# A change to a kernel

A Trainium2 kernel in Tile for eight cores. Each change is traced through the code before it is run; then its result is given, and at the end why.

## The inputs

From the reference program:

~~~python
D_MODEL = 2048
BATCH = 1
SEQ = 512
DEPTH = 1
HEAD_DIM = 128
ROPE_THETA = 10000.0
BLOCK = 128
A_PATTERNS = ((128, 1), (512, 4), (2048, 16))
A_HEADS_PER_GROUP = 4
A_GROUPS = len(A_PATTERNS)
A_HEADS = A_HEADS_PER_GROUP * A_GROUPS
A_QKV = A_HEADS * HEAD_DIM
A_OUT = A_HEADS_PER_GROUP * HEAD_DIM
B_Q_HEADS = 8
B_KV_HEADS = 2
B_GROUP = B_Q_HEADS // B_KV_HEADS
B_WINDOW = 128
B_Q = B_Q_HEADS * HEAD_DIM
B_KV = B_KV_HEADS * HEAD_DIM
IN_COLS = 3 * A_QKV + B_Q + 2 * B_KV + 2 * D_MODEL
PEER_HEADS = 8
PEER_QDIM = 256
PEER_HALF = PEER_QDIM // 2
N_KEYS = 128
N_EXPERTS = N_KEYS * N_KEYS
PEER_TOPK = 16
PEER_CHUNK = 128
PLE_DIM = 256
LN_EPS = 1e-5
DN_ALPHA = (2 * DEPTH) ** 0.25
DN_BETA = (8 * DEPTH) ** -0.25
kernel_name = "hybrid_dilated_swa_peer_deepnorm"
_drawn_inputs = setup_float32
def setup_float32(seed: int = 0) -> dict:
    key = jax.random.key(0)
    ks = jax.random.split(key, 18)
    f = jnp.float32
    def nrm(k, shape, scale):
        return jax.random.normal(k, shape, f) * scale
    return {
        "x": nrm(ks[0], (BATCH, SEQ, D_MODEL), 1.0),
        "p": nrm(ks[1], (DEPTH, BATCH, SEQ, PLE_DIM), 1.0),
        "w_in": nrm(ks[2], (DEPTH, D_MODEL, IN_COLS), D_MODEL ** -0.5),
        "sinks": nrm(ks[3], (DEPTH, B_Q_HEADS), 0.5),
        "w_branch_a": nrm(ks[4], (DEPTH, A_OUT, D_MODEL), A_OUT ** -0.5),
        "w_branch_b": nrm(ks[5], (DEPTH, B_Q, D_MODEL), B_Q ** -0.5),
        "w_out": nrm(ks[6], (DEPTH, D_MODEL, D_MODEL), DN_BETA * D_MODEL ** -0.5),
        "ln1_g": 1.0 + nrm(ks[7], (DEPTH, D_MODEL), 0.02),
        "ln1_b": nrm(ks[8], (DEPTH, D_MODEL), 0.02),
        "peer_wq": nrm(ks[9], (DEPTH, D_MODEL, PEER_HEADS * PEER_QDIM), D_MODEL ** -0.5),
        "peer_subkeys": nrm(ks[10], (DEPTH, PEER_HEADS, 2, N_KEYS, PEER_HALF), PEER_HALF ** -0.5),
        "peer_u": nrm(ks[11], (DEPTH, N_EXPERTS, D_MODEL), D_MODEL ** -0.5),
        "peer_v": nrm(ks[12], (DEPTH, N_EXPERTS, D_MODEL), DN_BETA * PEER_HEADS ** -0.5),
        "ple_gate": nrm(ks[13], (DEPTH, D_MODEL, D_MODEL), D_MODEL ** -0.5),
        "ple_proj": nrm(ks[14], (DEPTH, PLE_DIM, D_MODEL), DN_BETA * PLE_DIM ** -0.5),
        "ln2_g": 1.0 + nrm(ks[15], (DEPTH, D_MODEL), 0.02),
        "ln2_b": nrm(ks[16], (DEPTH, D_MODEL), 0.02),
    }
def setup_float32(seed=0):
    import zlib
    import numpy as np
    out = dict(_drawn_inputs(seed))
    spreads = {}
    factors = {'sinks': 8.0, 'ln2_g': 2.748, 'ln2_b': 2.901}
    for name, (base, spread) in spreads.items():
        noise = np.random.default_rng([zlib.crc32(name.encode()), seed]).standard_normal(out[name].shape)
        drawn = base * np.exp(spread * noise) if base else spread * noise
        out[name] = __import__('jax').numpy.asarray(drawn.astype(out[name].dtype))
    for name, factor in factors.items():
        out[name] = (out[name] * factor).astype(out[name].dtype)
    return out
def setup_inputs():
    return {k: jnp.asarray(v).astype(jnp.bfloat16) for k, v in setup_float32(0).items()}
~~~

## The kernel

This version passes the check below. Parts that the changes do not touch are left out, as marked.

~~~python
import numpy as np
import concourse.bass as bass
import concourse.tile as tile
from concourse import mybir
from concourse.kernels.custom_comms import mesh
BF = mybir.dt.bfloat16
F32 = mybir.dt.float32
U32 = mybir.dt.uint32
ALU = mybir.AluOpType
ACTF = mybir.ActivationFunctionType
AX = mybir.AxisListType
RG = [list(range(8))]
# ... lines 13 to 29 left out
def _tables():
    inv = 1.0 / (10000.0 ** (np.arange(0, 128, 2, dtype=np.float32) / np.float32(128)))
    tau = np.arange(512)
    nat = 2 * (tau % 256) + tau // 256
    ang = nat.astype(np.float32)[None, :] * inv.astype(np.float32)[:, None]
    c, s = np.cos(ang), np.sin(ang)
    rope = np.stack([np.concatenate([c, c], 0), np.concatenate([s, -s], 0)]).astype(np.float32)
    i = np.arange(128)
    blk = np.arange(128)
    off = 2 * (blk % 64) + blk // 64
# ... lines 40 to 46 stand in the diff
        g1o, g2o = dd % 2 == 0, dd % 8 == 0
        ok = [g0(0), g0(1), g1d, g2d, g0(-1), g0(0), g0(1), g1o, g1d, g2o, g2d]
        ma[p] = np.where(np.concatenate(ok, 1), 0.0, NEG)
    dq = off[:, None] - off[None, :]
    mb = np.where(np.concatenate([(dq + 128 >= 0) & (dq + 128 <= 127), (dq >= 0)], 1), 0.0, NEG)
# ... lines 52 to 58 stand in the diff
    import ml_dtypes
# ... lines 60 to 66 stand in the diff
    pid = nc.partition_id()
    par = pid % 2
    slot = pid // 2
    kvh = pid // 4
    x_d = ins["x"][0]
# ... lines 72 to 85 stand in the diff
                    nc.scalar.mul(out, in_, scale)
            else:
                if scale is None:
                    nc.vector.tensor_copy(out, in_)
# ... lines 90 to 96 stand in the diff
            return ps.tile([128, 8, 128], BF, name="auxt", tag="aux", bufs=2)
        def utr():
            return ps.tile([128, 8, 128], BF, name="utr", tag="utr", bufs=2)
        def b4(shape, dt, name):
            return blk.tile(shape, dt, name=name, tag="blk")
        def t8(shape, dt, name):
            return b8.tile(shape, dt, name=name, tag="b8")
        def sm2(shape, dt, name):
            return wk.tile(shape, dt, name=name, tag="t2", bufs=5)
        def a2a(out, in_):
            mesh.tile_mesh_alltoall_device(tc, out, in_, replica_groups=RG)
        def ag(out, in_):
            mesh.tile_mesh_allgather_device(tc, out, in_, "R p f -> S p R f", replica_groups=RG)
        with tc.manual_schedule(engines={mybir.EngineType.PE}):
            clock = [0.0]
            later = []
            def after(delay, cost, fn):
                later.append((clock[0] + delay, len(later), cost, fn))
            def due(limit):
                while True:
# ... lines 117 to 123 left out
            def pe(cost, fn, arrive=0.0):
                due(max(clock[0], arrive))
                clock[0] = max(clock[0], arrive)
                fn()
                clock[0] += cost
            fillers = []
            def fill():
                while any(e is not None for e in later):
                    nxt = min(e[0] for e in later if e is not None)
                    if nxt <= clock[0] or not fillers:
                        due(max(nxt, clock[0]))
                    else:
# ... lines 136 to 154 stand in the diff
                for h in range(2):
                    t = b4([128, 8, 256], BF, "wpair")
# ... lines 157 to 165 stand in the diff
            nc.scalar.dma_start(out=snk_b[:], in_=ins["sinks"][0:1, :].to_broadcast([128, 1]))
            ma = b4([128, 1408], BF, "ma")
            nc.scalar.dma_start(out=ma[:], in_=ma_d[bass.ds(par, 1), :, :].rearrange("a p t -> p (a t)"))
# ... lines 169 to 183 stand in the diff
                nc.sync.dma_start(out=lnr[n * 16:(n + 1) * 16, :], in_=ins[nm][0].rearrange("(c p) -> c p", p=128))
            wba = wk.tile([128, 4, 256], BF, name="wba", tag="ra")
            nc.sync.dma_start(out=wba[:], in_=ins["w_branch_a"][0].rearrange("(k p) c -> p k c", p=128))
            wbb = b4([128, 8, 256], BF, "wbb")
            nc.sync.dma_start(out=wbb[:], in_=ins["w_branch_b"][0].rearrange("(k p) c -> p k c", p=128))
            wo = []
            for k in range(2):
                t = b4([128, 2048], BF, "wo")
                nc.sync.dma_start(out=t[:], in_=ins["w_out"][0][k * 128:(k + 1) * 128, :])
                wo.append(t)
            xT = [t8([128, 8, 512], BF, "xT") for _ in range(2)]
            def x_block(tb):
                for h in range(2):
                    t = utr()
                    for k in range(8):
                        nc.tensor.transpose(t[:, k, :], xr[tb][:, (h * 8 + k) * 128:(h * 8 + k + 1) * 128], ident)
                    ov = xT[h][:].rearrange("p k (a m) -> p k a m", a=2)[:, :, :, tb * 64:(tb + 1) * 64]
                    evac(ov, t[:].rearrange("p k (m a) -> p k a m", a=2))
# ... lines 202 to 277 stand in the diff
                if kind == "b":
                    nc.scalar.activation(mx[:, 3:4], snk[:, 1:2], ACTF.Exp, bias=mx[:, 1:2])
                    nc.vector.tensor_tensor(mx[:, 2:3], mx[:, 2:3], mx[:, 3:4], ALU.add)
                nc.vector.reciprocal(mx[:, 2:3], mx[:, 2:3])
                def second():
                    t = auxt()
                    for m in range(n):
                        nc.tensor.transpose(t[:, m, :], pb[:, m * 128:(m + 1) * 128], ident)
                    pt = sm2([128, 7, 128], BF, "pt")
                    evac(pt[:, 0:n, :], t[:, 0:n, :])
                    def third():
                        o = aux()
                        for m in range(n):
                            nc.tensor.matmul(o[:, 0:128], pt[:, m, :], pieces[m][2], start=m == 0, stop=m == n - 1)
                        ob = wk.tile([128, 128], BF, name="ob", tag="ob")
                        nc.vector.tensor_scalar(ob[:], o[:, 0:128], mx[:, 2:3], None, ALU.mult)
                        def fourth():
                            t2 = auxt()
                            nc.tensor.transpose(t2[:, 0, :], ob[:], ident)
                            nc.scalar.copy(dst, t2[:, 0, :] if kind == "a" else t2[:, 0, :].rearrange("p (a m) -> p a m", a=2))
                            if done is not None:
                                done()
                        after(0.6 + n * 0.07, 0.07, fourth)
                    after(0.6 + n * 0.18, n * 0.07, third)
                after(1.2 + n * 0.35, n * 0.07, second)
            osA = cst.tile([128, 256], BF, name="osA")
            osB = cst.tile([128, 512], BF, name="osB")
            orA = b4([128, 8, 256], BF, "orA")
            orB = t8([128, 8, 512], BF, "orB")
            ob_v = osB[:].rearrange("p (a m) -> p a m", a=2)
# ... lines 308 to 336 stand in the diff
                st = [0]
                def part():
                    for k in range(st[0], st[0] + 4):
                        nc.tensor.matmul(q[:], gw[n](k, c), xall(k), start=k == 0, stop=k == 15)
                    st[0] += 4
                    if st[0] == 16:
                        nc.scalar.activation(sg[:, n * 2 + c, :], q[:], ACTF.Tanh, scale=0.5)
# ... lines 344 to 357 left out
            def tables():
# ... lines 359 to 362 left out
                for c in range(2):
                    nc.tensor.transpose(t[:, c, :], sk[:, c, :], ident)
                nc.scalar.copy(skT[:], t[:, 0:2, :])
            def p_table():
                t = utr()
                for tb in range(4):
                    for h in range(2):
                        nc.tensor.transpose(t[:, h * 4 + tb, :], pr[:, tb, h * 128:(h + 1) * 128], ident)
                for c in range(2):
# ... lines 372 to 396 stand in the diff
                    for c in range(16):
                        nc.tensor.matmul(st[:, 0:2 * n], ones, cat[:, c, :, :], start=c == 0, stop=c == 15)
                    mv = wk.tile([128, 3, n], F32, name="mv", tag="mv")
                    nc.vector.tensor_copy(mv[:, 0:2, :], st[:, 0:2 * n].rearrange("p (a t) -> p a t", a=2))
                    nc.vector.tensor_tensor(mv[:, 2, :], mv[:, 0, :], mv[:, 0, :], ALU.mult)
                    nc.vector.scalar_tensor_tensor(mv[:, 1, :], mv[:, 1, :], 1e-5, mv[:, 2, :], ALU.add, ALU.subtract)
                    nc.scalar.activation(mv[:, 1, :], mv[:, 1, :], ACTF.Sqrt)
                    nc.vector.reciprocal(mv[:, 1, :], mv[:, 1, :])
                    shp = [128, 16, n]
                    nc.vector.tensor_tensor(y, y, mv[:, 0:1, :].to_broadcast(shp), ALU.subtract)
                    nc.vector.tensor_tensor(y, y, mv[:, 1:2, :].to_broadcast(shp), ALU.mult)
# ... lines 408 to 414 stand in the diff
            sgv = sg[:].rearrange("p n (r t) -> p n r t", r=8)
            def branch(h, c, mg):
                hs = slice(h * 32, (h + 1) * 32)
                y = mm()
                for i in range(8):
                    nc.tensor.matmul(y[:, 256:512], wbb[:, i, c * 128:(c + 1) * 128],
                                     orB[:, i, :].rearrange("p (r t) -> p r t", r=8)[:, :, hs], start=i == 0, stop=i == 7)
                for j in range(4):
                    nc.tensor.matmul(y[:, 0:256], wba[:, j, c * 128:(c + 1) * 128], oA[:, j, :, hs], start=j == 0, stop=j == 3)
                m1 = wk.tile([128, 2, 256], BF, name="m1", tag="m1")
# ... lines 425 to 435 left out
            def mixed(h, mr):
                hs = slice(h * 32, (h + 1) * 32)
                q = aux()
                for r in range(8):
                    nc.tensor.matmul(q[:], ident, mr[:, r, :], start=r == 0, stop=r == 7)
                y = h1f[:, :, hs]
                nc.vector.scalar_tensor_tensor(y, xm[:, :, hs], ALPHA, q[:].rearrange("p (c t) -> p c t", c=16), ALU.mult, ALU.add)
                h1s = wk.tile([128, 16, 32], BF, name="h1s", tag="h1s", bufs=1)
                def cont():
# ... lines 445 to 451 stand in the diff
            tv = cst.tile([128, 4, 2, 16], F32, name="tv")
            ti = cst.tile([128, 4, 2, 16], U32, name="ti")
            bv = cst.tile([128, 4, 16], F32, name="bv")
            bi = cst.tile([128, 4, 16], U32, name="bi")
            gs = cst.tile([128, 4, 2], F32, name="gs")
            pk = cst.tile([128, 4, 3, 16], BF, name="pk")
            ksend = cst.tile([16, 3, 512], BF, name="ksend")
# ... lines 459 to 466 left out
            def queries(h):
                qT = sm2([128, 2, 256], BF, "qT")
                q = mm()
                for c in range(2):
                    for k in range(16):
                        nc.tensor.matmul(q[:, c * 256:(c + 1) * 256], wq(k, c), hk(h, k), start=k == 0, stop=k == 15)
                nc.scalar.copy(qT[:], q[:].rearrange("p (c t) -> p c t", c=2))
                after(4.2 + 1.0, 0.3, lambda: scores(h, qT))
            def scores(h, qT):
# ... lines 476 to 507 left out
                eq = wk.tile([128, 2, 32, 16], F32, name="eq", tag="w4", bufs=3)
                for c in range(2):
                    nc.vector.tensor_tensor(eq[:, c], abf[:, c, :].unsqueeze(2).to_broadcast([128, 32, 16]),
                                            iota16.unsqueeze(1).to_broadcast([128, 32, 16]), ALU.is_equal)
                    eqv = eq[:, c].rearrange("p (b k) a -> p b k a", b=2)
                    nc.vector.tensor_tensor(eqv, eqv, tif[:, :, c, :].unsqueeze(2).to_broadcast([128, 2, 16, 16]), ALU.mult)
# ... lines 514 to 520 stand in the diff
                    for c in range(3):
                        nc.tensor.transpose(t[0:16, c * 2 + tl, :], pk[:, h * 2 + tl, c, :], ident)
                nc.vector.tensor_copy(ksend[:, :, h * 256:(h + 1) * 256], t[0:16, 0:6, :].rearrange("p (c b) t -> p c (b t)", c=3))
                kr = wk.tile([128, 3, 32], BF, name="kr", tag="kr")
# ... lines 525 to 531 stand in the diff
                    nc.vector.tensor_tensor(oh[:, c], kr[:, c:c + 1, t0:t0 + 8].to_broadcast([128, 128, 8]), iota8, ALU.is_equal)
                nc.vector.tensor_tensor(oh[:, 0], oh[:, 0], kr[:, 2:3, t0:t0 + 8].to_broadcast([128, 128, 8]), ALU.mult)
                for e in range(2):
                    q = aux()
# ... lines 536 to 542 stand in the diff
                    gr[h] = g
                    for fn in on_gate[h]:
                        fn()
            def embed(c, pls):
                q = mm()
# ... lines 548 to 559 left out
            def embed_add(h, pls):
                plr = sm2([128, 8, 64], BF, "plr")
                a2a(plr[:], pls[h][:].rearrange("p s c t -> p s (c t)"))
                v = h1f[:, :, h * 32:(h + 1) * 32]
                nc.vector.scalar_tensor_tensor(v, v, 2.0 * ALPHA, plr[:].rearrange("p s (c t) -> p (s c) t", c=2), ALU.mult, ALU.add)
            on_gate = [[], []]
            def weigh(h, ec, gl):
# ... lines 567 to 574 stand in the diff
                        nc.tensor.matmul(q[:, h * 256:(h + 1) * 256], uts[ec][:, k, :], hk(h, k), start=k == 0, stop=k == 15)
                gl = wk.tile([128, 512], BF, name="gl", tag="gl", bufs=10)
                nc.scalar.activation(gl[:], q[:], ACTF.Gelu)
                for h in range(2):
                    if gr[h] is None:
                        on_gate[h].append(lambda h=h: weigh(h, ec, gl))
                    else:
                        weigh(h, ec, gl)
            for h in range(2):
                mg = wk.tile([128, 2, 256], BF, name="mg", tag="mg")
                ms = t8([128, 8, 16, 32], BF, "ms")
                mr = t8([128, 8, 512], BF, "mr")
                if h == 0:
                    fill()
                for c in range(2):
                    pe(1.6, lambda c=c: branch(h, c, mg))
                pe(1.1, fillers.pop(0)[1])
# ... lines 592 to 598 stand in the diff
            while hT[1] is None:
                nxt = min(e[0] for e in later if e is not None)
                if fillers and nxt > clock[0]:
                    cost, fn = fillers.pop(0)
                    fn()
# ... lines 604 to 610 stand in the diff
            pls = [wk.tile([128, 8, 2, 32], BF, name="pls", tag="m1") for _ in range(2)]
            due(max(hready, clock[0]))
            for c in range(2):
# ... lines 614 to 626 stand in the diff
                q = mm()
                for ci in range(4):
                    c = c4 * 4 + ci
                    for ec in range(16):
                        nc.tensor.matmul(q[:, ci * 128:(ci + 1) * 128], vt[ec][:, c * 128:(c + 1) * 128],
                                         gr[b // 2][:, :, ec, bs], start=ec == 0, stop=ec == 15)
                evac(snd[:, :, c4 * 4:(c4 + 1) * 4, :], q[:].rearrange("p (c s i) -> p s c i", c=4, s=8))
            def finish_block(b, rcv):
                q = aux()
                for r in range(8):
                    nc.tensor.matmul(q[:, 0:256], ident, rcv[:, r, :], start=r == 0, stop=r == 7)
                y2 = wk.tile([128, 16, 16], F32, name="y2", tag="mg")
                nc.vector.scalar_tensor_tensor(y2[:], h1f[:, :, b * 16:(b + 1) * 16], 0.5, q[:, 0:256].rearrange("p (c i) -> p c i", c=16), ALU.mult, ALU.add)
                h2 = wk.tile([128, 16, 16], BF, name="h2", tag="h2")
# ... lines 641 to 647 stand in the diff
                fo = wk.tile([128, 2048], BF, name="fo", tag="w4", bufs=3)
                for h in range(2):
                    t = utr()
                    for c in range(8):
                        nc.tensor.transpose(t[:, c, :], frv[:, :, h * 8 + c], ident)
                    evac(fo[:, h * 1024:(h + 1) * 1024], t[:].rearrange("p c d -> p (c d)"))
                nc.sync.dma_start(out=o_v[b, 0], in_=fo[0:64, :])
                nc.scalar.dma_start(out=o_v[b, 1], in_=fo[64:128, :])
            for b in range(4):
                snd = wk.tile([128, 8, 16, 16], BF, name="snd", tag="w4", bufs=3)
                for c4 in range(4):
# ... lines 659 to 663 stand in the diff
~~~

## The check

Each version is built for the chip and then run in the instruction-level simulator with its race detector on. The run must end, and the outputs must be finite and agree with the reference within bounds. A version can fail by a data race, a semaphore race, a deadlock, NaN or inf, wrong values, a read of memory that it has not written, or a refusal by the build. The simulator fills memory that was never written with NaN and refuses most reads of bytes that still belong to an earlier tile. Tile gives a tile its slot at its first write; tiles of one tag take their slots in the order in which the code first writes them, while other ready work may be reordered; a deadlock over slots is found when the kernel is built.

## Change 1, to the kernel above

~~~diff
--- before.py
+++ after.py
@@ -40,7 +40,7 @@
     ma = np.zeros((2, 128, 1408), np.float32)
     for p in range(2):
         def g0(rel):
-            d = (2 * i + p)[:, None] - (128 * rel + off)[None, :]
+            d = (2 * i + p)[:, None] - (128 * rel + 2 * (blk % 64) + np.where(blk < 64, p, 1 - p))[None, :]
             return (d >= 0) & (d <= 128)
         dd = i[:, None] - i[None, :]
         g1d, g2d = (dd >= 0) & (dd % 2 == 0), (dd >= 0) & (dd % 8 == 0)
@@ -52,7 +52,7 @@
     ident = np.eye(128, dtype=np.float32)
     swap = np.roll(ident, 64, axis=0)
     ones = np.full((128, 128), 1.0 / 2048, np.float32)
-    iota = np.tile(np.repeat(np.arange(128, dtype=np.float32), 8)[None, :], (128, 1))
+    iota = np.tile(np.arange(128, dtype=np.float32)[None, :], (128, 1))
     return rope, ma, mb.astype(np.float32), np.concatenate([ident, swap, ones, iota], 1)
 def kernel(tc, ins, outs):
     from contextlib import ExitStack
@@ -60,7 +60,7 @@
     nc = tc.nc
     bf = ml_dtypes.bfloat16
     rope_np, ma_np, mb_np, c_np = _tables()
-    rope_d = nc.inline_tensor(rope_np, name="rope_tab")
+    rope_d = nc.inline_tensor(rope_np.astype(bf), name="rope_tab")
     ma_d = nc.inline_tensor(ma_np.astype(bf), name="mask_a")
     mb_d = nc.inline_tensor(mb_np.astype(bf), name="mask_b")
     c_d = nc.inline_tensor(c_np.astype(bf), name="consts")
@@ -72,14 +72,14 @@
     w_d = ins["w_in"][0]
     with ExitStack() as es:
         cst = es.enter_context(tc.tile_pool(name="cst", bufs=1))
-        blk = es.enter_context(tc.tile_pool(name="blk", bufs=19))
+        blk = es.enter_context(tc.tile_pool(name="blk", bufs=21))
         b8 = es.enter_context(tc.tile_pool(name="b8", bufs=6))
         wk = es.enter_context(tc.tile_pool(name="wk", bufs=2))
         ps = es.enter_context(tc.tile_pool(name="ps", bufs=2, space=bass.MemoryType.PSUM))
         flip = [0]
-        def evac(out, in_, scale=None):
+        def evac(out, in_, scale=None, act=False):
             flip[0] += 1
-            if flip[0] % 2:
+            if act or flip[0] % 2:
                 if scale is None:
                     nc.scalar.copy(out, in_)
                 else:
@@ -90,7 +90,7 @@
                 else:
                     nc.vector.tensor_scalar(out, in_, scale, None, ALU.mult)
         def mm():
-            return ps.tile([128, 512], F32, name="mm", tag="mm", bufs=2)
+            return ps.tile([128, 512], F32, name="mm", tag="mm", bufs=4)
         def aux():
             return ps.tile([128, 512], F32, name="aux", tag="aux", bufs=2)
         def auxt():
@@ -136,19 +136,26 @@
                         cost, fn = fillers.pop(0)
                         fn()
                         clock[0] += cost
-            cc = cst.tile([128, 1408], BF, name="cc")
+            cc = cst.tile([128, 512], BF, name="cc")
             nc.scalar.dma_start(out=cc[:], in_=c_d[:, :])
-            ident, swap, ones = (cc[:, i * 128:(i + 1) * 128] for i in range(3))
-            iota8 = cc[:, 384:1408].rearrange("p (i t) -> p i t", t=8)
+            ident, swap, ones, iota = (cc[:, i * 128:(i + 1) * 128] for i in range(4))
             xr = []
             for tb in range(4):
                 t = b4([128, 2048], BF, "xr")
                 nc.sync.dma_start(out=t[:], in_=x_d[tb * 128:(tb + 1) * 128, :])
                 xr.append(t)
+            wqd = []
+            v = w_d[:, bass.ds(pid * 512, 512)].rearrange("(k p) c -> p k c", p=128)
+            for h in range(4):
+                t = b4([128, 4, 512], BF, "wqd")
+                nc.sync.dma_start(out=t[:], in_=v[:, h * 4:(h + 1) * 4, :])
+                wqd.append(t)
             def load_mat(col):
                 t = b4([128, 16, 128], BF, "wm")
                 nc.sync.dma_start(out=t[:], in_=w_d[:, bass.ds(col, 128)].rearrange("(k p) c -> p k c", p=128))
                 return t
+            w_sn = load_mat(4096 + pid * 128 + kvh * 1024)
+            w_qB = load_mat(4608 + pid * 128)
             def load_pair(dram):
                 res = []
                 v = dram.rearrange("(k p) c -> p k c", p=128)
@@ -157,9 +164,10 @@
                     nc.sync.dma_start(out=t[:], in_=v[:, h * 8:(h + 1) * 8, :])
                     res.append(t)
                 return lambda k, c: res[k // 8][:, k % 8, c * 128:(c + 1) * 128]
-            rp = t8([128, 2, 768], F32, "rp")
+            rp = b4([128, 2, 1024], BF, "rp")
             nc.scalar.dma_start(out=rp[:, :, 0:512], in_=rope_d[:, :, :].rearrange("a p t -> p a t"))
             nc.scalar.dma_start(out=rp[:, :, 512:768], in_=rope_d[:, :, bass.ds(par * 256, 256)].rearrange("a p t -> p a t"))
+            nc.scalar.dma_start(out=rp[:, :, 768:1024], in_=rope_d[:, :, bass.ds(256 - par * 256, 256)].rearrange("a p t -> p a t"))
             mb = cst.tile([128, 256], BF, name="mb")
             nc.scalar.dma_start(out=mb[:], in_=mb_d[:, :])
             snk_b = cst.tile([128, 1], BF, name="snk_b")
@@ -169,15 +177,6 @@
             snk = cst.tile([128, 2], F32, name="snk")
             nc.vector.tensor_scalar(snk[:, 0:1], snk_b[:], 1.0 / SCALE, None, ALU.mult)
             nc.vector.tensor_copy(snk[:, 1:2], snk_b[:])
-            wm = {}
-            order = [("kB", 5632 + kvh * 128), ("vB", 5888 + kvh * 128), ("qB", 4608 + pid * 128)]
-            for g in range(3):
-                col = g * 512 + slot * 128
-                order += [(f"kA{g}", 1536 + col), (f"vA{g}", 3072 + col), (f"qA{g}", col)]
-            arrive = {}
-            for i, (nm, col) in enumerate(order):
-                wm[nm] = load_mat(col)
-                arrive[nm] = 12.0 + 3.25 * i
             gw = [load_pair(w_d[:, bass.ds(6144 + n * 2048 + pid * 256, 256)]) for n in range(2)]
             lnr = cst.tile([64, 128], BF, name="lnr")
             for n, nm in enumerate(("ln1_g", "ln1_b", "ln2_g", "ln2_b")):
@@ -202,76 +201,110 @@
             for tb in range(4):
                 pe(1.1, lambda tb=tb: x_block(tb), 4.5 + 1.7 * tb)
             xm = cst.tile([128, 16, 64], BF, name="xm")
-            xo = t8([128, 16, 256], BF, "xo")
-            for h in range(2):
-                nc.vector.tensor_copy(xo[:, h * 8:(h + 1) * 8, :], xT[h][:, :, bass.ds(par * 256, 256)])
             for h in range(2):
                 nc.vector.tensor_copy(xm[:, h * 8:(h + 1) * 8, :], xT[h][:, :, bass.ds(pid * 64, 64)])
+            iot = cst.tile([128, 128, 8], BF, name="iot")
+            nc.vector.tensor_copy(iot[:], iota.unsqueeze(2).to_broadcast([128, 128, 8]))
+            iota8 = iot[:]
             def xall(k):
                 return xT[k // 8][:, k % 8, :]
-            def to_blocks(dst, src):
-                nc.scalar.copy(dst.rearrange("p (b a m) -> p a b m", b=4, a=2), src.rearrange("p (a b m) -> p a b m", b=4, a=2))
-            def project(w, own):
-                n = 256 if own else 512
+            zs = t8([128, 8, 512], BF, "zs")
+            zr = t8([128, 8, 512], BF, "zr")
+            zsn = cst.tile([128, 512], BF, name="zsn")
+            zrn = t8([128, 8, 512], BF, "zrn")
+            def quad(j):
                 q = mm()
                 for k in range(16):
-                    nc.tensor.matmul(q[:, 0:n], w[:, k, :], xo[:, k, :] if own else xall(k), start=k == 0, stop=k == 15)
-                return q
-            def roped(nm, own):
-                n = 256 if own else 512
-                tab = rp[:, :, 512:768] if own else rp[:, :, 0:512]
-                o = cst.tile([128, n], BF, name=nm)
-                def first():
-                    q = project(wm[nm], own)
-                    a = wk.tile([128, 2, 512], BF, name="ra", tag="ra")
-                    nc.vector.tensor_tensor(a[:, 0, 0:n], q[:, 0:n], tab[:, 0, :], ALU.mult)
-                    nc.vector.tensor_tensor(a[:, 1, 0:n], q[:, 0:n], tab[:, 1, :], ALU.mult)
-                    def second():
+                    nc.tensor.matmul(q[:], wqd[k // 4][:, k % 4, j * 128:(j + 1) * 128], xall(k), start=k == 0, stop=k == 15)
+                nc.scalar.copy(zs[:, 2 * j, :], q[:])
+                nc.vector.tensor_copy(zs[:, 2 * j + 1, 0:256], q[:, 256:512])
+                nc.vector.tensor_copy(zs[:, 2 * j + 1, 256:512], q[:, 0:256])
+            def single(w, dst):
+                q = mm()
+                for k in range(16):
+                    nc.tensor.matmul(q[:], w[:, k, :], xall(k), start=k == 0, stop=k == 15)
+                nc.scalar.copy(dst, q[:])
+            zq = cst.tile([128, 512], BF, name="zq")
+            for j in range(4):
+                pe(4.2, lambda j=j: quad(j), 11.0 + 2.0 * j)
+            a2a(zr[:], zs[:])
+            pe(4.2, lambda: single(w_sn, zsn[:]), 19.0)
+            ag(zrn[:], zsn[:])
+            pe(4.2, lambda: single(w_qB, zq[:]), 22.0)
+            def blocks(ap):
+                return ap.rearrange("p (b a m) -> p a b m", b=4, a=2)
+            def halves(ap):
+                return ap.rearrange("p (a b m) -> p a b m", a=2, b=4)
+            def roped(src, tab, dst, in_blocks):
+                n, w = src.shape[1], src.shape[2]
+                a = wk.tile([128, 2, 768], BF, name="ra", tag="ra")
+                for e in range(2):
+                    nc.vector.tensor_tensor(a[:, e, 0:n * w].rearrange("p (n w) -> p n w", n=n), src,
+                                            tab[:, e:e + 1, :].to_broadcast([128, n, w]), ALU.mult)
+                def second():
+                    for c0 in range(0, n * w, 512):
+                        m = min(512, n * w - c0)
                         r = aux()
-                        nc.tensor.matmul(r[:, 0:n], ident, a[:, 0, 0:n], start=True, stop=False)
-                        nc.tensor.matmul(r[:, 0:n], swap, a[:, 1, 0:n], start=False, stop=True)
-                        if own:
-                            nc.scalar.copy(o[:], r[:, 0:n])
+                        nc.tensor.matmul(r[:, 0:m], ident, a[:, 0, c0:c0 + m], start=True, stop=False)
+                        nc.tensor.matmul(r[:, 0:m], swap, a[:, 1, c0:c0 + m], start=False, stop=True)
+                        if in_blocks:
+                            nc.scalar.copy(blocks(dst), halves(r[:]))
                         else:
-                            to_blocks(o[:], r[:])
-                    after(n * 0.0082 + 1.6, n * 0.001, second)
-                pe(n * 0.0082, first, arrive[nm])
-                return o
-            def values(nm, own):
-                nb = 2 if own else 4
-                o = cst.tile([128, nb, 128], BF, name=nm)
-                if own:
-                    def first():
-                        q = mm()
-                        for b in range(nb):
-                            for k in range(16):
-                                nc.tensor.matmul(q[:, b * 128:(b + 1) * 128], xo[:, k, b * 128:(b + 1) * 128], wm[nm][:, k, :], start=k == 0, stop=k == 15)
-                        nc.scalar.copy(o[:], q[:, 0:nb * 128].rearrange("p (b c) -> p b c", b=nb))
-                    pe(2.1, first, arrive[nm])
-                    return o
-                def first():
-                    q = project(wm[nm], False)
-                    v_ = sm2([128, 512], BF, "v_")
-                    to_blocks(v_[:], q[:])
-                    def second():
-                        t = auxt()
-                        for b in range(4):
-                            nc.tensor.transpose(t[:, b, :], v_[:, b * 128:(b + 1) * 128], ident)
-                        nc.scalar.copy(o[:], t[:, 0:4, :])
-                    after(4.2 + 1.0, 0.3, second)
-                pe(4.2, first, arrive[nm])
-                return o
+                            nc.scalar.copy(dst[:, c0:c0 + m], r[:, 0:m])
+                after(1.3, n * w * 0.001, second)
+            def tokens_major(src, n, o):
+                t = auxt()
+                for b in range(n):
+                    nc.tensor.transpose(t[:, b, :], src[:, b * 128:(b + 1) * 128], ident)
+                nc.scalar.copy(o[:], t[:, 0:n, :])
+            tab_t, tab_o, tab_ox = rp[:, :, 0:512], rp[:, :, 512:768], rp[:, :, 512:1024]
+            qB = cst.tile([128, 512], BF, name="qB")
+            kB = cst.tile([128, 512], BF, name="kB")
+            vB = cst.tile([128, 4, 128], BF, name="vB")
+            qAt = cst.tile([128, 768], BF, name="qAt")
+            kA0 = cst.tile([128, 512], BF, name="kA0")
+            kA12 = cst.tile([128, 512], BF, name="kA12")
+            vA0 = cst.tile([128, 4, 128], BF, name="vA0")
+            vA1 = cst.tile([128, 2, 128], BF, name="vA1")
+            vA2 = cst.tile([128, 2, 128], BF, name="vA2")
+            zf = zrn[:].rearrange("p r t -> p (r t)")
+            def consume_a():
+                roped(zr[:, 3:4, :], tab_ox, kA0[:], True)
+                roped(zr[:, 0:3, 0:256], tab_o, qAt[:], False)
+                roped(zr[:, 4:6, 0:256], tab_o, kA12[:], False)
+                v_ = sm2([128, 512], BF, "v_")
+                nc.vector.tensor_copy(blocks(v_[:]), halves(zr[:, 6, :]))
+                after(1.5, 0.3, lambda: tokens_major(v_[:], 4, vA0))
+                after(0.5, 0.15, lambda: tokens_major(zr[:, 7, 0:256], 2, vA1))
+            def consume_b():
+                roped(zq[:].unsqueeze(1), tab_t, qB[:], True)
+                kz = sm2([128, 512], BF, "kz")
+                nc.vector.tensor_copy(kz[:], zf[:, bass.ds(2048 + kvh * 512, 512)])
+                roped(kz[:].unsqueeze(1), tab_t, kB[:], True)
+                v_ = sm2([128, 512], BF, "v_")
+                vz = sm2([128, 512], BF, "vz")
+                nc.vector.tensor_copy(vz[:], zf[:, bass.ds(3072 + kvh * 512, 512)])
+                nc.vector.tensor_copy(blocks(v_[:]), halves(vz[:]))
+                after(2.5, 0.3, lambda: tokens_major(v_[:], 4, vB))
+                v2 = sm2([128, 256], BF, "v2")
+                nc.vector.tensor_copy(v2[:], zf[:, bass.ds(pid * 256, 256)])
+                after(2.5, 0.15, lambda: tokens_major(v2[:], 2, vA2))
             def nat(t, b):
                 return t[:, b * 128:(b + 1) * 128]
             def attend(kind, pieces, mask, init, dst, done=None):
                 n = len(pieces)
                 w = n * 128
-                s = ps.tile([128, 1024], F32, name="s", tag="s", bufs=1)
-                for m, (ql, kr, _) in enumerate(pieces):
-                    nc.tensor.matmul(s[:, m * 128:(m + 1) * 128], ql, kr, start=True, stop=True)
                 sm = wk.tile([128, 896], F32, name="sm", tag="w4", bufs=3)
-                mx = wk.tile([128, 4], F32, name="mx", tag="mx")
-                nc.vector.tensor_tensor_reduce(sm[:, 0:w], s[:, 0:w], mask, 1.0, init, ALU.add, ALU.max, mx[:, 0:1])
+                mx = wk.tile([128, 5], F32, name="mx", tag="mx")
+                for c0 in range(0, n, 4):
+                    s = mm()
+                    m1 = min(n, c0 + 4)
+                    for m in range(c0, m1):
+                        nc.tensor.matmul(s[:, (m - c0) * 128:(m - c0 + 1) * 128], pieces[m][0], pieces[m][1], start=True, stop=True)
+                    last = m1 == n
+                    sl = slice(c0 * 128, m1 * 128)
+                    nc.vector.tensor_tensor_reduce(sm[:, sl], s[:, 0:(m1 - c0) * 128], mask[:, sl], 1.0, init if c0 == 0 else mx[:, 4:5],
+                                                   ALU.add, ALU.max, mx[:, 0:1] if last else mx[:, 4:5])
                 nc.vector.tensor_scalar(mx[:, 1:2], mx[:, 0:1], -SCALE, None, ALU.mult)
                 pb = sm2([128, 896], BF, "pb")
                 nc.scalar.activation(pb[:, 0:w], sm[:, 0:w], ACTF.Exp, bias=mx[:, 1:2], scale=SCALE, accum_out=mx[:, 2:3])
@@ -308,29 +341,24 @@
             def attend_b(b):
                 pcs = [(nat(qB, b), nat(kB, kb), vB[:, kb, :]) for kb in ((b - 1, b) if b else (0,))]
                 attend("b", pcs, mb[:, (0 if b else 128):256], snk[:, 0:1], ob_v[:, :, b * 64:(b + 1) * 64],
-                       (lambda: ag(orB[:], osB[:])) if b == 3 else None)
+                       (lambda: (ag(orB[:], osB[:]), after(4.0, 0.0, lambda: None))) if b == 3 else None)
             def attend_a(u):
                 sl = slice(u * 128, (u + 1) * 128)
-                pcs = [(qA[0][:, sl], nat(kA[0], kb), vA[0][:, kb, :]) for kb in ((1, 2, 3) if u else (0, 1))]
+                pcs = [(qAt[:, sl], nat(kA0, kb), vA0[:, kb, :]) for kb in ((1, 2, 3) if u else (0, 1))]
                 for g in (1, 2):
                     for kb in range(u + 1):
-                        pcs.append((qA[g][:, sl], kA[g][:, kb * 128:(kb + 1) * 128], vA[g][:, kb, :]))
+                        qo, ko = g * 256, (g - 1) * 256
+                        pcs.append((qAt[:, qo + u * 128:qo + (u + 1) * 128], kA12[:, ko + kb * 128:ko + (kb + 1) * 128], (vA1 if g == 1 else vA2)[:, kb, :]))
                 attend("a", pcs, ma[:, 512:1408] if u else ma[:, 0:512], -3e38, osA[:, sl],
-                       (lambda: (ag(orA[:], osA[:]), after(6.5, 0.0, lambda: None))) if u else None)
-            kB = roped("kB", False)
-            vB = values("vB", False)
-            qB = roped("qB", False)
-            kA, vA, qA = [], [], []
-            for g in range(3):
-                own = g > 0
-                kA.append(roped(f"kA{g}", own))
-                vA.append(values(f"vA{g}", own))
-                if g == 0:
-                    for b in range(4):
-                        after(0.1 + 3.0 * b, 0.2, lambda b=b: attend_b(b))
-                qA.append(roped(f"qA{g}", True))
-            after(3.2, 0.5, lambda: attend_a(0))
-            after(5.6, 0.5, lambda: attend_a(1))
+                       (lambda: ag(orA[:], osA[:])) if u else None)
+            consume_a()
+            after(2.0, 0.0, consume_b)
+            after(6.5, 0.4, lambda: attend_a(0))
+            after(8.6, 0.4, lambda: attend_b(0))
+            after(9.8, 0.6, lambda: attend_a(1))
+            after(12.0, 0.2, lambda: attend_b(1))
+            after(14.0, 0.2, lambda: attend_b(2))
+            after(16.0, 0.2, lambda: attend_b(3))
             sg = b4([128, 4, 512], BF, "sg")
             def gate(n, c):
                 q = mm()
@@ -372,25 +400,33 @@
                     for a in range(2):
                         nc.vector.tensor_copy(pT[:, c, :].rearrange("p (h a r t) -> p a r h t", h=2, a=2, r=4)[:, a],
                                               t[:, c * 4:(c + 1) * 4, :].rearrange("p r (h t a) -> p a r h t", h=2, a=2)[:, a])
-            uts = []
-            def u_load():
+            uts, urs = [], []
+            def u_fetch():
+                if len(urs) < 16:
+                    ec = len(urs)
+                    ur = b4([128, 2048], BF, "ur")
+                    nc.sync.dma_start(out=ur[:], in_=ins["peer_u"][0][ec * 128:(ec + 1) * 128, :])
+                    urs.append(ur)
+            def u_load(act=False):
                 ec = len(uts)
-                ur = wk.tile([128, 2048], BF, name="ur", tag="ur", bufs=2)
-                nc.sync.dma_start(out=ur[:], in_=ins["peer_u"][0][ec * 128:(ec + 1) * 128, :])
+                if ec < 12 or ec >= len(urs):
+                    u_fetch()
                 ut = b4([128, 16, 128], BF, "ut")
                 uts.append(ut)
                 for h in range(2):
                     t = utr()
                     for k in range(8):
-                        nc.tensor.transpose(t[:, k, :], ur[:, (h * 8 + k) * 128:(h * 8 + k + 1) * 128], ident)
-                    evac(ut[:, h * 8:(h + 1) * 8, :], t[:])
+                        nc.tensor.transpose(t[:, k, :], urs[ec][:, (h * 8 + k) * 128:(h * 8 + k + 1) * 128], ident)
+                    evac(ut[:, h * 8:(h + 1) * 8, :], t[:], act=act)
+            for _ in range(2):
+                u_fetch()
             fillers.append((0.3, tables))
             fillers.append((0.6, p_table))
             for _ in range(12):
                 fillers.append((1.1, u_load))
             def layer_norm(y, n, gi, dst, cont):
                 cat = wk.tile([128, 16, 2, n], BF, name="cat", tag="cat", bufs=1)
-                nc.scalar.copy(cat[:, :, 0, :], y)
+                nc.vector.tensor_copy(cat[:, :, 0, :], y)
                 nc.scalar.activation(cat[:, :, 1, :], y, ACTF.Square)
                 def stats():
                     st = aux()
@@ -408,7 +444,7 @@
                     nc.vector.tensor_tensor(y, y, lnp[:, gi, :].unsqueeze(2).to_broadcast(shp), ALU.mult)
                     nc.vector.tensor_tensor(dst, y, lnp[:, gi + 1, :].unsqueeze(2).to_broadcast(shp), ALU.add)
                     cont()
-                after(0.4 + 0.06 * n, 0.55, stats)
+                after(0.5 + 0.04 * n, 0.55, stats)
             h1f = cst.tile([128, 16, 64], F32, name="h1f")
             hT = [None, None]
             oA = orA[:].rearrange("p (j a) (r t) -> p j (a r) t", j=4, r=4)
@@ -445,7 +481,7 @@
                     hT[h] = t8([128, 8, 512], BF, "hT")
                     ag(hT[h][:], h1s[:].rearrange("p c t -> p (c t)"))
                     nc.vector.tensor_tensor(y, y, lnp[:, 1, :].unsqueeze(2).to_broadcast([128, 16, 32]), ALU.add)
-                    after(11.5, 4.2, lambda: queries(h))
+                    after(9.0, 4.2, lambda: queries(h))
                 layer_norm(y, 32, 0, h1s[:], cont)
             def hk(h, k):
                 return hT[h][:, :, k * 32:(k + 1) * 32]
@@ -514,7 +550,7 @@
                     idf = wk.tile([128, 32], F32, name="idf", tag="idf")
                     nc.vector.tensor_reduce(idf[:], eq[:, c], AX.X, ALU.add)
                     nc.vector.tensor_copy(pk[:, hb, c, :], idf[:].rearrange("p (b k) -> p b k", b=2))
-                after(17.0 if h == 0 else 22.0, 0.4, lambda: pack(h))
+                after(16.0 if h == 0 else 20.0, 0.4, lambda: pack(h))
             def pack(h):
                 t = auxt()
                 for tl in range(2):
@@ -525,7 +561,7 @@
                 mesh.tile_mesh_alltoall_device(tc, kr[:], ksend[:, :, h * 256:(h + 1) * 256], "R k c (S t) -> S (R k) c t", replica_groups=RG)
                 gsd = t8([128, 8, 16, 32], BF, "gsd")
                 for t0 in range(0, 32, 8):
-                    after(6.5 + t0 * 0.28, 0.6, lambda t0=t0: one_hot(h, t0, kr, gsd))
+                    after((16.0 if h == 0 else 14.0) + t0 * 0.3, 0.6, lambda t0=t0: one_hot(h, t0, kr, gsd))
             def one_hot(h, t0, kr, gsd):
                 oh = wk.tile([128, 2, 128, 8], BF, name="oh", tag="w4", bufs=3)
                 for c in range(2):
@@ -536,7 +572,7 @@
                     for i in range(4):
                         nc.tensor.matmul(q[:, i * 128:(i + 1) * 128], oh[:, 1, :, e * 4 + i], oh[:, 0, :, e * 4 + i], start=True, stop=True)
                     a = t0 + e * 4
-                    evac(gsd[:].rearrange("p s l t -> p (s l) t")[:, :, a:a + 4], q[:].rearrange("p (t i) -> p i t", t=4))
+                    evac(act=True, out=gsd[:].rearrange("p s l t -> p (s l) t")[:, :, a:a + 4], in_=q[:].rearrange("p (t i) -> p i t", t=4))
                 if t0 == 24:
                     g = t8([128, 8, 16, 32], BF, "gr")
                     a2a(g[:].rearrange("p s l t -> p s (l t)"), gsd[:].rearrange("p s l t -> p s (l t)"))
@@ -567,8 +603,6 @@
                 gv = gr[h][:, :, ec, :]
                 nc.vector.tensor_tensor(gv, gv, gl[:, h * 256:(h + 1) * 256].rearrange("p (r t) -> p r t", r=8), ALU.mult)
             def expert(ec):
-                while len(uts) <= ec:
-                    u_load()
                 q = mm()
                 for h in range(2):
                     for k in range(16):
@@ -592,7 +626,7 @@
                 for c2 in range(8):
                     pe(0.55, lambda c2=c2: w_out_part(c2, mg, ms))
                 a2a(mr[:], ms[:].rearrange("p s c t -> p s (c t)"))
-                after(9.0, 2.1, lambda h=h, mr=mr: mixed(h, mr))
+                after(5.2, 2.1, lambda h=h, mr=mr: mixed(h, mr))
             pj = cst.tile([128, 2, 256], BF, name="pj")
             nc.sync.dma_start(out=pj[:], in_=ins["ple_proj"][0].rearrange("(k p) c -> p k c", p=128))
             pg = load_pair(ins["ple_gate"][0])
@@ -604,7 +638,7 @@
                     clock[0] += cost
                 else:
                     due(max(nxt, clock[0]))
-            hready = clock[0] + 9.5
+            hready = clock[0] + 8.0
             while fillers:
                 cost, fn = fillers.pop(0)
                 pe(cost, fn)
@@ -614,13 +648,23 @@
                 pe(4.8, lambda c=c: embed(c, pls), hready)
             for h in range(2):
                 embed_add(h, pls)
+            vt = []
+            def v_fetch():
+                ec = len(vt)
+                if ec < 16:
+                    t = b4([128, 2048], BF, "vt")
+                    nc.sync.dma_start(out=t[:], in_=ins["peer_v"][0][ec * 128:(ec + 1) * 128, :])
+                    vt.append(t)
             for ec in range(16):
-                pe(4.2 if ec < len(uts) else 5.3, lambda ec=ec: expert(ec))
-            vt = []
-            for ec in range(16):
-                t = b4([128, 2048], BF, "vt")
-                nc.sync.dma_start(out=t[:], in_=ins["peer_v"][0][ec * 128:(ec + 1) * 128, :])
-                vt.append(t)
+                if len(uts) < 16:
+                    u_fetch()
+                    if ec >= 1:
+                        pe(1.1, lambda: u_load(True))
+                else:
+                    v_fetch()
+                pe(4.2, lambda ec=ec: expert(ec))
+            while len(vt) < 16:
+                v_fetch()
             o_v = outs[0][0].rearrange("(r4 b i a) d -> b a r4 i d", r4=4, b=4, i=16, a=2)
             def v_part(b, c4, snd):
                 bs = slice((b % 2) * 16, (b % 2) * 16 + 16)
@@ -641,7 +685,7 @@
                 def cont():
                     fr = wk.tile([128, 8, 256], BF, name="fr", tag="w4", bufs=3)
                     ag(fr[:], h2[:].rearrange("p i c -> p (i c)"))
-                    after(8.0, 1.1, lambda: write_block(b, fr))
+                    after(6.2, 1.1, lambda: write_block(b, fr))
                 layer_norm(y2[:], 16, 2, h2[:].rearrange("p i c -> p c i"), cont)
             def write_block(b, fr):
                 frv = fr[:].rearrange("p r (i c) -> p (r i) c", c=16)
@@ -659,5 +703,5 @@
                     pe(4.25, lambda c4=c4: v_part(b, c4, snd))
                 rcv = wk.tile([128, 8, 256], BF, name="rcv", tag="w4", bufs=3)
                 a2a(rcv[:], snd[:].rearrange("p s c i -> p s (c i)"))
-                after(4.5, 0.6, lambda b=b, rcv=rcv: finish_block(b, rcv))
+                after(3.6, 0.6, lambda b=b, rcv=rcv: finish_block(b, rcv))
             fill()
~~~

### Trace

1. Hunks in order.
- Mask `g0` takes key offsets by own parity. The iota constant shrinks to 128 columns. The rope table becomes bf16.
- `blk` 19→21; `evac` gains `act`; `mm` 2→4 banks. `cc` has 512 columns.
- `wqd`, `w_sn` and `w_qB` replace `wm`. `rp` moves to tag `blk`, with a third part at 768:1024.
- `xo` goes and `iot` arrives. `quad`, `single`, one `a2a` and one `ag` replace the projections. `roped` is rewritten; `consume_a` and `consume_b` are new.
- `attend` works in chunks of 4 through `mm`, and tag `s` goes.
- `attend_a` uses new names. `u_fetch` moves `ur` into `blk`.
- LayerNorm copies on VectorE. Delays change. One-hot evacuation is forced to ScalarE. `u_load` and `vt` loads move into the expert loop.

2. PSUM. Before: `mm` 2, `aux` 2, `utr` 2, `s` [128,1024] fp32 = 2 banks, total 8. After: `mm` 4, `aux` 2, `utr` 2, total 8. The Trainium skill's PSUM page gives 8 banks of 2 KiB, so this fits.

3. SBUF growth. `blk` +8192; `ur` −8192; `ra` 2×1024 = +2048; `cc` 2816→1024 with `iot` 2048: +256; `zsn`, `zq` +2048. The old K/Q/V tiles are 8704 bytes and the new ones 8704. Net is about +4352 bytes. `pT`, `pr`, `sk` and `lnp` are allocated on lines left out, so no total can be formed. This remains the open risk.

4. Column ownership. Core pid computes columns pid*512..+511, piece j at pid*512+j*128. Columns 0–1535 are Q, 1536–3071 K, 3072 on V. So cores 0–2 hold Q groups, 3–5 K groups, 6–7 V groups 0 and 1, with j = slot. `zs[:, 2*j]` goes to the even core of slot j, and `zs[:, 2*j+1]` has halves swapped for the odd core. Thus `zr[:, r, 0:256]` is always own parity. `zr[:, 0:3]`, `3:4`, `4:6`, 6 and 7 are q, k0, k1/k2, v0, v1, as `consume_a` uses them.

5. `w_sn`: `4096 + pid*128 + kvh*1024`. pid 0→4096, pid 3→4480 (V group 2); pid 4→5632, 5→5760 (kB); 6→5888, 7→6016 (vB). After the gather, kB is row 4+kvh = 2048+kvh*512, vB row 6+kvh = 3072+kvh*512, and v2 starts at pid*256 = slot*512+par*256. All three match the slices.

6. Does the own-parity-first layout agree with mask and rope? `tab_ox` is table columns par*256 then 256−par*256, matching the halves. `blocks(dst)` from `halves(r[:])` puts 64 own-parity tokens first in each block; the mask uses `np.where(blk < 64, p, 1 - p)`. `v_` gets the same order. QB and kB use the unrotated table, and `off` still serves `mb`. The layout is consistent.

7. `roped` shapes. Q: n=3, w=256, 768 columns; chunks 0–511 and 512–767 each fit one bank. `a` is [128,2,768]. k12: 512. The broadcast `tab[:, e:e+1, :]` gives [128,1,w] to [128,n,w]. These are legal VectorE operands in SBUF.

8. Tag `ra` has 2 slots, and `wba` holds one until the branches. Can three `roped` calls in one go lock? VectorE's second product waits for `second` of the first. On PE the order is vA1 transposes (0.5, reading `zr` only), then the three `second` calls (1.3), then v0 transposes (1.5). No PE item ahead of a `second` needs VectorE work behind the waiting product. Consume_b enters at 2.0, after those; its own products free the same way. No cycle.

9. Tag `t2`, 5 slots: `v_`, then `kz`, `vz`, `v_`, `v2` make five. By the delays alone, with the costs left out, the transposes come at 4.5, before attend at 6.5 writes `pb`. It drains.

10. `attend`, u=1: n=7, chunk 0–3 with accumulator into `mx[:, 4:5]`, chunk 4–6 with init `mx[:, 4:5]` into `mx[:, 0:1]`. n=4 or 2: one chunk writes `mx[:, 0:1]`. Only one tensor input is PSUM. Tile places the wait between the two reductions. Each score matmul starts fresh in disjoint columns, so cleared has_written bits do no harm.

11. `quad`: ScalarE and VectorE both read bank `q`. The Trainium skill's PSUM page makes simultaneous reads of one bank and quadrant a collision; Tile serializes two engines' same-bank accesses of one tile, so this closes.

12. Tag `blk`, 21 slots: xr 4, wqd 4, w_sn, w_qB, rp, ma, gw 4, wbb, wo 2 = 19, then sg and orA = 21. The next tiles take slots of `xr`/`wqd`, freed by PE work already emitted. Fillers: u_load 0..11 fetch `ur` 2..13, three alive at most. Fill's window is about 24 units with roughly 17 of gate parts first, so few `ut` exist while wbb, wo, orA and sg live. Two pops remain available for the h loop.

13. Expert loop: ec=0 fetches ur14; ec=1 fetches ur15 and loads ut12; ec=4 loads ut15; vt0 starts at ec=5, when ut0–4 are spent. Each `uts[ec]` exists before `expert(ec)`. Peak with `wq` and `pg` as pairs: 13+4+4 = 21, and `pg` is already spent by `embed`. The last five `vt` follow.

14. Tag `b8`, 6 slots: xT 2, zs, zr, zrn, orB = 6. ms follows when zs is sent. Late: hT 2, gsd 2, gr 2 = 6. No excess.

15. `gl`, 10 slots: could more than ten experts be emitted before gr[1]? Query 9, scores 5.2, pack 20, one-hot 14+7.2 sum to about 55 after hT[1]. Experts start about 22 after it and also yield to one-hot and u_load work, so ten are emitted, as many as there are slots. Four `mm` banks add slack.

16. One-hot: `iot` is written by VectorE from `cc[:, 384:512]`, each index repeated 8 times, equal to the old constant. The keyword call `evac(act=True, out=..., in_=...)` is valid.

17. Weighing: no fault follows from printed lines. The riskiest new access is the read of `zr` with own parity first, closed by the swapped copies in `quad` and the new mask. Residual risks are the unformable SBUF total and slot order around left-out lines. The forecast is a pass.

Verdict before the run: it passes the check (chance of passing: 75 in 100).

### Result

The version was refused by the build.

~~~text
ValueError: Not enough space for pool "wk" with 48.4375 kb per partition, max_allocated=0 in MemoryType.SB. There was 45.375 kb per partition left
Pool allocated at kernel.py:77
~~~

## Trying a fix

The message says pool `wk` wants 48.4375 kb per partition and 45.375 kb remain after `cst`, `blk` and `b8`: 3.0625 kb, or 3136 bytes, are missing. Step 3 counted the growth but left it open. `blk` going from 19 to 21 slots (+8192) cancels tag `ur` (-8192). What is left is `ra` at 768 columns (+2048), `iot` with the smaller `cc` (+256), and the new `cst` tiles `zsn` and `zq` (+2048): 4352 bytes, against a margin of 1216. A repair must supply at least 3136 bytes. Tag `gl` reserves ten slots of 1024 bytes, first written only by `expert`. `zsn`, `zq`, `qB` and `kB` have exactly that size and finish before it, so they can share those slots; undoing the wider `ra` alone gives too little.

~~~diff
--- before.py
+++ after.py
@@ -211,5 +211,5 @@
             zs = t8([128, 8, 512], BF, "zs")
             zr = t8([128, 8, 512], BF, "zr")
-            zsn = cst.tile([128, 512], BF, name="zsn")
+            zsn = wk.tile([128, 512], BF, name="zsn", tag="gl", bufs=10)
             zrn = t8([128, 8, 512], BF, "zrn")
             def quad(j):
@@ -225,5 +225,5 @@
                     nc.tensor.matmul(q[:], w[:, k, :], xall(k), start=k == 0, stop=k == 15)
                 nc.scalar.copy(dst, q[:])
-            zq = cst.tile([128, 512], BF, name="zq")
+            zq = wk.tile([128, 512], BF, name="zq", tag="gl", bufs=10)
             for j in range(4):
                 pe(4.2, lambda j=j: quad(j), 11.0 + 2.0 * j)
@@ -259,6 +259,6 @@
                 nc.scalar.copy(o[:], t[:, 0:n, :])
             tab_t, tab_o, tab_ox = rp[:, :, 0:512], rp[:, :, 512:768], rp[:, :, 512:1024]
-            qB = cst.tile([128, 512], BF, name="qB")
-            kB = cst.tile([128, 512], BF, name="kB")
+            qB = wk.tile([128, 512], BF, name="qB", tag="gl", bufs=10)
+            kB = wk.tile([128, 512], BF, name="kB", tag="gl", bufs=10)
             vB = cst.tile([128, 4, 128], BF, name="vB")
             qAt = cst.tile([128, 768], BF, name="qAt")
~~~

`cst` shrinks by 4096 bytes and `wk` stays at its size, so 960 bytes remain. The four tiles take four of ten `gl` slots with no wait. Their last readers are the gather of `zsn`, `roped` and `attend_b`, all emitted by the first `fill()`, ahead of any `expert`, so no slot cycle arises. What remains is a fault that the refusal hid: slot order in `blk` or `b8`, or a wrong value, partly on left-out lines. Chance of passing: 77 in 100.

The patched version deadlocked.

~~~text
concourse.bass_interp.DeadlockException: Deadlock detected!
Tile mx_529 (needed by I-535, InstCustomDveAnt from kernel.py::306) is waiting for a slot of tag 'mx' (without tag= or offset=, a tile's tag is its name) of pool 'wk' (bufs=2); all of that tag's slots are held by mx_492, mx_518.
If the tiles on a line above must be live at the same time, raise bufs= for their tag or give some of them another tag.
Core 0, ins I-540, InstCustomDveAnt from kernel.py::306 deadlocked waiting for instruction I-535, InstCustomDveAnt from kernel.py::306 to complete in instruction I-540
Core 0, ins I-541, InstTensorScalarPtr from kernel.py::308 deadlocked waiting for instruction I-540, InstCustomDveAnt from kernel.py::306 to complete in instruction I-541
[cut]
~~~

### A second try, on top of the first

The space fault is gone; the build went on to a deadlock it had hidden. The shown part of the cut message has `mx_529`, needed by I-535, waiting while `mx_492` and `mx_518` hold both slots. Four score matmuls before I-535 and three before I-540 fit the chunks of `attend_a(1)`; the holders are then `attend_a(0)` and `attend_b(0)`. An `mx` lives until its `third` divides by the sum. The ids leave no instruction between the second and third attend, so the `second` of `attend_a(0)` likely comes after both. Its `pt` must then follow the `pb` of `attend_a(1)` in tag `t2`; that `pb` waits for `mx_529`, and `third` waits for `pt`: a cycle. The change's spacings 6.5, 8.6, 9.8 set it off. A repair can supply a third `mx`; six small slots cover all six attends and keep the schedule.

~~~diff
--- before.py
+++ after.py
@@ -296,5 +296,5 @@
                 w = n * 128
                 sm = wk.tile([128, 896], F32, name="sm", tag="w4", bufs=3)
-                mx = wk.tile([128, 5], F32, name="mx", tag="mx")
+                mx = wk.tile([128, 5], F32, name="mx", tag="mx", bufs=6)
                 for c0 in range(0, n, 4):
                     s = mm()
~~~

Six attends run and six slots exist, so no `mx` waits. `attend_a(1)` can then write its `pb`, and the earlier `pt` follows. Four more slots of 20 bytes fit in the 960 left, even padded to 128 each. In `t2`, four `pb` and one `pt` fill five slots; the `pt` of `attend_b(0)` comes after the first releases. A later slot cycle, in `t2`, `blk` or `ob`, or a wrong value, remains possible. Chance of passing: 72 in 100.

The patched version passed the check.

The run confirms that the space suffices and that more `mx` slots end the deadlock; it was not made on a chip. The cyclic order through `t2` stays inferred, partly from left-out lines, as does the need for six slots over three. Both patches cure their faults without a part undone. They give up fresh `cst` tiles and four small slots. A later `attend_a(1)` is another, untried place.

## Why change 1 failed

Space: pools are reserved whole, one after another, and the build refuses the first that does not fit. The shortfall against the net growth shows about 1216 bytes free in the earlier kernel, and that slack protected it.

Slots: a tile keeps its slot until its last use. Tiles of one tag are first written in code order, so a later stage's `pt` cannot pass an earlier-emitted `pb`. With two `mx` slots, a third attend emitted before the `second` of the first closes that cycle, because the `pt` that the first needs then stands behind a `pb` that waits for an `mx` slot. The earlier kernel passed with two under its own spacing of the attends, `0.1 + 3.0 * b` and 3.2 to 5.6, and its single score reduction.

On a chip. The build refuses this version, so no program exists and nothing reaches a chip.

The trace in hindsight. Step 3 went wrong. Its sum of "about +4352" recounts correctly, but it stopped at "so no total can be formed" and step 17 carried the question on as a residual risk.

The printed tiles could be added. With padding, `wk` shows 47808 bytes, `cst` 28384, `blk` 86016 and `b8` 49152: 211360 in all. The Trainium skill's SBUF page gives about 208 KiB usable, or 212992. Only about 1632 bytes remain, while `pT`, `skT`, `lnp`, `pr` and `sk` are still uncounted. Their pools are not printed, so this was strong evidence for a refusal rather than proof.

The steps on slots also missed the second fault. Step 9 let `t2` drain before the attends and step 10 followed `mx` inside one attend; neither counted the attends alive at once. The patched version passed, so the layout, mask and ownership that steps 4 to 6 derive met the check.

To carry over. When a change adds slots to a pool of large tiles and new constant tiles, add every printed pool in bytes against the usable partition size, and treat a remainder smaller than the known but unprinted tiles as a likely refusal. When it also respaces deferred stages, count for every tag, the smallest too, how many calls can be open before the first one's last stage is emitted.
